# A change to a kernel

A Trainium2 kernel in raw Bass. Each change is traced through the code before it is run; then its result is given, and at the end why.

## The inputs

From the reference program:

~~~python
D_MODEL = 1024
BATCH = 1
SEQ = 256
DEPTH = 1
DEC_BATCH = 8
DEC_SEQ = 1
PAST_LEN = 2048
PAGE_SIZE = 128
D_MIX = D_MODEL
CONV_CH = D_MIX // 2
CONV_WIDTH = 31
GDN_HEADS = 4
GDN_DK = 128
GDN_DV = 128
GDN_QK = GDN_HEADS * GDN_DK
GDN_V = GDN_HEADS * GDN_DV
QKV_CH = 2 * GDN_QK + GDN_V
SHORT_CONV = 4
GDN_CHUNK = 64
N_MEM = 256
X_HEADS = 4
X_HEAD_DIM = D_MODEL // X_HEADS
N_EXPERTS = 32
TOP_K = 4
D_EXPERT = D_MODEL
SWIGLU_LIMIT = 7.0
SWIGLU_ALPHA = 1.702
NORM_EPS = 1e-6
OFF_QKV = 2 * CONV_CH
OFF_Z = OFF_QKV + QKV_CH
OFF_A = OFF_Z + GDN_V
OFF_B = OFF_A + GDN_HEADS
P_IN = OFF_B + GDN_HEADS
kernel_name = 'hymba_conformer_gdn_moe_step'
~~~

The reference program's inputs, by name, type and shape:

~~~text
x_prompt: float32 [1, 256, 1024]
mem_prompt: float32 [1, 256, 1024]
x_sample: float32 [8, 1, 1024]
state_conformer_conv: float32 [1, 8, 30, 512]
state_gdn_conv: float32 [1, 8, 3, 1536]
state_gdn: float32 [1, 8, 4, 128, 128]
cache_mem_k: float32 [1, 8, 256, 4, 256]
cache_mem_v: float32 [1, 8, 256, 4, 256]
w_in: float32 [1, 1024, 3080]
b_glu: float32 [1, 1024]
w_dw: float32 [1, 31, 512]
b_dw: float32 [1, 512]
ln_g: float32 [1, 512]
ln_b: float32 [1, 512]
w_sc: float32 [1, 4, 1536]
a_log: float32 [1, 4]
dt_bias: float32 [1, 4]
g_onorm: float32 [1, 128]
w_out: float32 [1, 1024, 1024]
g_mix: float32 [1, 1024]
g_xattn: float32 [1, 1024]
g_mem: float32 [1, 1024]
w_xq: float32 [1, 1024, 1024]
w_mk: float32 [1, 1024, 1024]
w_mv: float32 [1, 1024, 1024]
w_xo: float32 [1, 1024, 1024]
g_moe: float32 [1, 1024]
w_router: float32 [1, 1024, 32]
b_router: float32 [1, 32]
w_gu: float32 [1, 32, 1024, 2048]
b_gu: float32 [1, 32, 2048]
w_dn: float32 [1, 32, 1024, 1024]
b_dn: float32 [1, 32, 1024]
g_final: float32 [1024]
~~~

## The kernel

This version passes the check below. Parts that the changes do not touch are left out, as marked.

~~~python
import math
from contextlib import ExitStack
import concourse.bass as bass
from concourse import mybir
ALU = mybir.AluOpType
ACT = mybir.ActivationFunctionType
AX = mybir.AxisListType
F32 = mybir.dt.float32
I32 = mybir.dt.int32
U32 = mybir.dt.uint32
P = 128
def pre_moe_jobs(levels, sample_groups):
# ... lines 13 to 54 left out
def bass_hymba_step(nc, a, outs):
# ... lines 56 to 58 left out
    (y_prompt, y_sample, o_conf_p, o_short_p, o_gdn_p, o_mem_k, o_mem_v, o_conf_s, o_short_s, o_gdn_s) = outs
    TP = x_prompt.shape[1]
    TS = x_sample.shape[0]
    T = TP + TS
    D = x_prompt.shape[2]
    KT = D // P
    NT = TP // P
    H = st_gdn.shape[2]
    BH = TS * H
    E = w_gu.shape[1]
# ... lines 69 to 78 left out
    SLOTS = 64
    RANKED = SLOTS - x_sample.shape[0]
    EPS = 1e-6
    SCATTER_BANKS = (7, 6, 0, 1)
    ADD_ORDER = [4 * (n % 2) + n // 2 for n in range(8)]
    GROUP = 4
    NG = BH // GROUP
    ROWS = [(0, 0, P), (1, P, P), (2, TP, TS)]
    with ExitStack() as ctx:
        def sb(name, shape, dt=F32):
            t = ctx.enter_context(nc.sbuf_tensor(name, shape, dt))
            return t[tuple(slice(None) for _ in shape)]
        sems = {}
        def sem(name):
            if name not in sems:
                sems[name] = ctx.enter_context(nc.semaphore(name))
            return sems[name]
# ... lines 96 to 102 stand in the diff
            return bank[job(key) % 8]
        def open_bank(pe, key):
            n = job(key)
            if key not in TAIL and n >= 8:
                pe.wait_ge(sem(f"drained{n % 8}"), n // 8)
        def uses(key):
            n = job(key)
            if key in TAIL:
                return sum(1 for m in range(N_PRE) if m % 8 == n % 8) + 1
            return n // 8 + 1
        def filled(ins, key):
            ins.then_inc(sem(f"filled{job(key) % 8}"), 1)
# ... lines 115 to 118 left out
        def wait_drained(eng, *key):
            eng.wait_ge(sem(f"drained{job(key) % 8}"), uses(key))
        ring = sb("ring", [P, 12, 2048])
        region_m = sb("region_m", [P, 8192])
        region_p = sb("region_p", [P, 10560])
        scratch = ring[:, 8:12, :].rearrange("p s n -> p (s n)")
# ... lines 125 to 127 left out
        ident = sb("ident", [P, P])
        tri = sb("tri", [P, P])
        tri_strict = sb("tri_strict", [P, P])
        ones = sb("ones", [P, P])
        iota = sb("iota", [P, 2 * SLOTS])
        par = sb("par", [P, 2, P])
        xT = sb("xT", [P, KT, T])
        hT = sb("hT", [P, KT, T])
        mix = sb("mix", [P, KT, T])
        rn = sb("rn", [P, 2, T])
        folded = sb("folded", [P, T])
        fold = sb("fold", [P, E])
        sig = sb("sig", [P, 2, T])
        wab = sb("wab", [P, KT, E])
        iota_s = wab.rearrange("p k n -> p (k n)")[:, 0:2 * SLOTS]
        own_slot = wab.rearrange("p k n -> p (k n)")[:, 2 * SLOTS:2 * SLOTS + E]
        wr = sb("wr", [P, KT, E])
        br_bc = sb("br_bc", [P, E])
        small = sb("small", [P, 512])
        eps_t = sb("eps_t", [P, 4])
        inv_len = carve(region_m, 0, 2 * H * T, "p (f t) -> p f t", f=2 * H)
        x_tok = carve(region_m, 0, 3 * D, "p (t d) -> p t d", t=3)
        xn_tok = carve(region_m, 3 * D, 3 * D, "p (t d) -> p t d", t=3)
# ... lines 151 to 159 left out
        mix_sq = mix
        def tiles(base, at):
            return [carve(base, at + c * 512, 512, "p (h n) -> p h n", h=H) for c in range(NT)]
# ... lines 163 to 175 left out
        mem_tok = carve(region_p, 3204, 2 * D, "p (t d) -> p t d", t=2)
        mk_tok = carve(region_m, 4096, 2 * D, "p (t d) -> p t d", t=2)
        mv_tok = carve(region_m, 6144, 2 * D, "p (t d) -> p t d", t=2)
        qT = carve(region_p, 0, KT * T, "p (c t) -> p c t", c=KT)
        oT = carve(region_p, 2112, KT * T, "p (c t) -> p c t", c=KT)
        probs = carve(region_p, 4224, 2048, "p (t h m) -> p t h m", t=NT, h=XH)
        pT = carve(region_p, 6272, 2048, "p (h u t) -> p h u t", h=XH, u=2)
        q_bc = carve(region_p, 6272, 4096, "p (s n) -> p s n", s=4)
        kv = [v.rearrange("p (t d) -> p t d", t=2)
              for v in [ring[:, 8 + i, :] for i in range(4)] + [region_m[:, 4096:6144]]]
        NKV = len(kv)
        s_sc = sb("s_sc", [P, 2, BH])
# ... lines 188 to 192 left out
        s_prod = [carve(region_p, 2112 + 512 * m, 512) for m in range(2)]
        v_blocks = carve(region_p, 5252, 8 * P, "p (r n) -> p r n", r=8)
        s_pr = mix[0:BH, 0, 0:NMEM]
        q_s = mix[0:TS, 2:6, :].rearrange("p a b -> p (a b)")[:, 0:D]
        s_attn_rows = mix[:, 2:4, :].rearrange("p a b -> p (a b)")[:, 0:512]
# ... lines 198 to 204 stand in the diff
        lg_rep = carve(region_p, 3200, 3 * (E + 4), "p (t e) -> p t e", t=3)
        top8 = carve(region_p, 3328, 24, "p (t e) -> p t e", t=3)
        key8 = carve(region_p, 3360, 24, "p (t e) -> p t e", t=3)
        mask = carve(region_p, 3392, 3 * E, "p (t e) -> p t e", t=3)
        gate = carve(region_p, 3488, 3 * E, "p (t e) -> p t e", t=3)
        posm = carve(region_p, 3584, 3 * E, "p (t e) -> p t e", t=3)
        neg_top = carve(region_p, 3680, 4)
        gsum = carve(region_p, 3688, 4)
        cmax = carve(region_p, 3696, 8)
        sel = carve(region_p, 4000, 3 * SLOTS, "p (t s) -> p t s", t=3)
        gsel = carve(region_p, 4192, 3 * P, "p (t s) -> p t s", t=3)
        scat = carve(region_p, 4576, T)
        one_hot = carve(region_p, 4840, SLOTS)
        hg_rows = carve(region_p, 4904, 512)
        xg = carve(region_p, 5416, 512)
        xl = carve(region_p, 5928, 512)
        sg = carve(region_p, 6440, 512)
        act_rows = carve(region_p, 6952, 512)
        y_rows = carve(region_p, 7464, 512)
# ... lines 224 to 231 stand in the diff
        for name, n in (("mix", 8), ("xattn", 8), ("mem", 8), ("moe", 8), ("b_glu", 8),
                        ("b_dw", CF), ("ln_g", CF), ("ln_b", CF), ("onorm", 1), ("w_sc", SC * QF)):
            PR[name] = at
            at += n
        PAR_ROWS = at
# ... lines 237 to 282 left out
        def wslot(g):
            return ring[:, 2 * (g % 4):2 * (g % 4) + 2, :].rearrange("p s n -> p (s n)").rearrange(
                "p (k n) -> p k n", k=KT)
        block = ctx.enter_context(nc.Block())
        PIECES = 6
        NSLOT = 8
        UNROLL = 4
# ... lines 290 to 293 left out
        EXTRA = NSLOT
        extra = [v.rearrange("p a b -> p (a b)")[:, 0:2 * D] for v in (hT, mix)]
        def slot_of(n, first):
            return n if first and n <= EXTRA else (n - 1) % NSLOT
        def piece_slot(j):
            if j < 6:
                return ring[:, 2 * j:2 * j + 2, :].rearrange("p s n -> p (s n)")
            return region_m[:, 4096 * (j - 6):4096 * (j - 5)]
        def gu_rows(j, v):
            return extra[v] if j == EXTRA else piece_slot(j)[:, 2 * v * D:2 * (v + 1) * D]
        def landed(q, n):
            return 48 * q + 16 * ((n - 1) // NSLOT + 1)
        def landed_first(n):
            return 32 if n == EXTRA else 16 if n < EXTRA else 16 * ((n - 1) // NSLOT + 1)
        @block.sync
        def _(sp):
# ... lines 310 to 331 left out
            for g, (_, w, c0) in enumerate(GROUPS):
# ... lines 333 to 343 left out
                if g == 7:
# ... lines 345 to 349 left out
                    for c in range(NT):
# ... lines 351 to 359 left out
            for n in (0, 1, 4, 5, 6, 7, 2, 3):
# ... lines 361 to 369 left out
                sp.dma_start(piece_slot(n), piece_src(n // PIECES, n % PIECES)).then_inc(sem(f"piece{n}"), 16)
            for i in range(6):
                wait_filled(sp, "h_tok", i)
            wait_filled(sp, "s_attn_t")
            src = piece_src(EXTRA // PIECES, EXTRA % PIECES)
            for v in range(2):
                sp.dma_start(extra[v], src[:, 2 * v * D:2 * (v + 1) * D]).then_inc(sem(f"piece{EXTRA}"), 16)
            for n in range(EXTRA + 1, PIECES * UNROLL):
# ... lines 378 to 394 stand in the diff
            pool.memset(ident[:, :], 0.0)
            pool.memset(tri[:, :], 1.0)
            pool.memset(tri_strict[:, :], 1.0)
            pool.memset(masks, 0.0)
# ... lines 399 to 403 left out
            pool.iota(iota[:, :], [[0, 2], [1, SLOTS]], 1, 0, allow_small_or_imprecise_dtypes=True).then_inc(
                sem("const0"), 1)
            pool.wait_ge(sem("const0"), 1)
            pool.memset(iota[:, :].rearrange("p (u s) -> p u s", u=2)[:, :, RANKED:SLOTS], -1e6)
            pool.affine_select(out=ident[:, :], in_=ident[:, :], compare_op=ALU.not_equal, fill=1.0, base=0,
# ... lines 409 to 414 left out
            for j in range(4):
                ins = pool.tensor_copy(pick[:, j, :, :].rearrange("p k h -> p (k h)"), ident[:, 33 * j:33 * j + 29:4])
# ... lines 417 to 429 left out
            pool.dma_start(o_conf_s[0, :, 0:HC - 1, :], st_conf[0, :, 1:HC, :]).then_inc(sem("stores"), 16)
            pool.dma_start(o_short_s[0, :, 0:HS - 1, :], st_short[0, :, 1:HS, :]).then_inc(sem("stores"), 16)
            wait_filled(pool, "ab")
            pool.iota(own_slot, [[0, E]], RANKED + 1, 1, allow_small_or_imprecise_dtypes=True)
            pool.iota(iota_s, [[0, 2], [1, SLOTS]], 1, 0, allow_small_or_imprecise_dtypes=True).then_inc(
                sem("sample_slots"), 1)
            pool.wait_ge(sem("sample_slots"), 1)
            pool.memset(iota_s.rearrange("p (u s) -> p u s", u=2)[:, :, 0:RANKED], -1e6).then_inc(
# ... lines 438 to 454 left out
            for t in range(2):
                for hf in range(2):
                    wait_drained(pool, "mk", 2 * hf + t)
# ... lines 458 to 461 left out
            for b in range(TS):
                if b >= 4:
                    pool.wait_ge(sem("k_used"), b - 3)
                pool.dma_start(q_bc[:, b % 4, :], q_scratch[b:b + 1, :].to_broadcast([P, D])).then_inc(
# ... lines 466 to 469 left out
            for d in range(8):
                wait_drained(pool, "attn", d)
            wait_filled(pool, "s_attn", 1)
            pool.dma_start(bias_sb[0:E, :], b_gu[0, :, 0:D]).then_inc(sem("biases_in"), 16)
# ... lines 474 to 485 stand in the diff
                open_bank(pe, key)
                pe.wait_ge(sem(f"group{g % 4}"), 16 * (g // 4 + 1))
                w = wslot(g)
                for k in range(KT):
# ... lines 490 to 494 left out
            def token_sums(key, sq, s, copies):
                open_bank(pe, key)
                pe.wait_ge(sem(s), 1)
                for t in range(NT):
                    pe.matmul(ps(key)[:, 2 * t:2 * t + 2], sq[:, t * P:(t + 1) * P], ones[:, 0:2], start=True, stop=True)
                for j in range(copies):
                    m = pe.matmul(ps(key)[32 * j:32 * j + 32, 2 * NT:2 * NT + 2], sq[:, TP:TP + 32], ones[:, 0:2],
                                  start=True, stop=True)
                filled(m, key)
            def column_sums(key, sq, n, width):
                open_bank(pe, key)
                for i, k in enumerate(range(n)):
# ... lines 507 to 516 left out
            def fold_rows(key, src, n):
# ... lines 518 to 520 left out
                for t, r0, m in ROWS:
                    ins = pe.matmul(ps(key)[0:m, n * t:n * t + n], folded[:, r0:r0 + m], fold[:, 0:n], start=True,
# ... lines 523 to 525 left out
            def stay_busy(dst, n, r=4):
                for _ in range(n):
                    pe.matmul(dst[:, 0:r * P].rearrange("p (r n) -> p r n", r=r), ones[:, :],
                              ones[:, :].unsqueeze(1).to_broadcast([P, r, P]), start=True, stop=True)
            pe.wait_ge(sem("ones_set"), 1)
            for key in sorted(JOB, key=JOB.get):
# ... lines 532 to 535 left out
                if kind == "gmix":
# ... lines 537 to 539 left out
                    filled(pe.transpose(ps(key)[:, 0:8], rows[0:8, 0, :], ident[0:8, 0:8]), key)
                elif kind == "param":
# ... lines 542 to 545 left out
                    filled(pe.transpose(ps(key)[:, 0:n], rows[0:n, key[1], :], ident[0:n, 0:n]), key)
                elif kind in ("xn_t", "x_t"):
# ... lines 548 to 550 left out
                    for t, r0, m in ROWS:
                        if key == ("xn_t", 0):
                            pe.wait_ge(sem(f"xn{t}"), 1)
                        ins = pe.transpose(ps(key)[:, r0:r0 + m], rows_in[0:m, t, c * P:(c + 1) * P], ident[0:m, 0:m])
# ... lines 555 to 852 left out
                elif kind == "s_prob_t":
                    open_bank(pe, key)
                    pe.wait_ge(sem("s_probs"), 1)
                    for m in range(2):
                        ins = pe.transpose(ps(key)[:, m * BH:(m + 1) * BH], s_pr[:, m * P:(m + 1) * P],
                                           ident[0:BH, 0:BH])
# ... lines 859 to 874 left out
                elif kind == "s_attn_t":
                    open_bank(pe, key)
                    wait_drained(pe, "s_attn", 1)
                    for n in range(4):
                        ins = pe.transpose(ps(key)[:, n * P:(n + 1) * P], s_attn_rows[:, n * P:(n + 1) * P],
                                           ident[:, :])
# ... lines 881 to 894 left out
                elif kind == "h_tok":
                    t, hf = divmod(key[1], 2)
                    _, r0, m = ROWS[t]
                    open_bank(pe, key)
                    for u in range(4):
                        ins = pe.transpose(ps(key)[0:m, u * P:(u + 1) * P], hT[:, 4 * hf + u, r0:r0 + m], ident[:, :])
# ... lines 901 to 914 left out
            def halves(n, lhs, rhs0, rhs1, start, stop):
                for u, rhs in ((0, rhs0), (1, rhs1)):
                    ins = pe.matmul(bank[n][u * SLOTS:(u + 1) * SLOTS, :], lhs, rhs, start=start, stop=stop)
                return ins
            def gather(i, last):
                pe.wait_ge(sem("sel_ready"), i + 1)
                pe.wait_ge(sem("hg_rows_ready"), i + 1)
                for t, r0, m in ROWS[0:last + 1]:
                    ins = halves(2, sel[0:m, t, :], h_tok[0:m, t, 0:512], h_tok[0:m, t, 512:1024], t == 0, t == last)
                ins.then_inc(sem("gathered"), 1)
            def turn(n, dst_bank, s):
                for c in range(4):
                    ins = pe.transpose(bank[dst_bank][:, c * P:(c + 1) * P], n[:, c * P:(c + 1) * P], ident[:, :])
                ins.then_inc(sem(s), 1)
            def turn_gathered(i):
# ... lines 930 to 953 stand in the diff
                        pe.wait_ge(sem("scat_added"), 8 * i + (n - 2))
                    pe.matmul(bank[SCATTER_BANKS[n % 4]][:, 0:T], y_rows[u * SLOTS:(u + 1) * SLOTS, c * P:(c + 1) * P],
                              scat[u * SLOTS:(u + 1) * SLOTS, :], start=True, stop=True).then_inc(
                        sem("scattered"), 1)
            gather(0, 2)
            stay_busy(bank[4], 3, 1)
# ... lines 960 to 986 stand in the diff
                    n = PIECES * u + s
                    j = slot_of(n, first)
                    pe.wait_ge(sem(f"piece{j}"), landed_first(n) if first else landed(q, n))
                    w = piece_slot(j)
                    for v in range(4):
                        ins = halves(5, act_t[:, v, (s - 4) * SLOTS:(s - 3) * SLOTS],
                                     w[:, v * D:v * D + 512], w[:, v * D + 512:(v + 1) * D],
                                     False, s == 5 and v == 3)
# ... lines 995 to 1035 stand in the diff
                act.dma_start(dst, src).then_inc(sem(s), 16)
            load(rows[PR["mix"]:PR["mix"] + 8, 0, :], g_mix[0].rearrange("(c p) -> c p", p=P), "gmix_in")
            load(short_rows, st_short[0].rearrange("b j c -> (b j) c"), "short_in")
            load(dtb, dt_bias[0:1, :].to_broadcast([P, H]), "ab_par")
            load(alog, a_log[0:1, :].to_broadcast([P, H]), "ab_par")
# ... lines 1041 to 1053 left out
            def gain_and_square(kind, d, gain, sq, h_sem, sq_sem):
                wait_drained(act, kind, d)
                act.mul(hT[:, d, :], xT[:, d, :], pcol(gain, d)).then_inc(sem(h_sem), 1)
                act.activation(sq[:, d * T:(d + 1) * T], xT[:, d, :], ACT.Square).then_inc(sem(sq_sem), 1)
            def token_roots(key, n, dst, s, bias):
                wait_filled(act, *key)
                link(act.activation(dst[0:n, :], ps(key)[0:n, 0:6:2], ACT.Ln, bias=eps_t[0:n, 0:1], scale=1.0 / D))
                drained(act.activation(dst[0:n, :], dst[0:n, :], ACT.Exp, scale=-0.5, bias=bias), key)
# ... lines 1062 to 1068 left out
            link(act.activation(x_rs, x_ss, ACT.Ln, bias=eps_t[:, 0:1], scale=1.0 / D))
# ... lines 1070 to 1073 left out
            for c in range(1, 8, 2):
                wait_filled(act, "xn_t", c)
                drained(act.mul(hT[:, c, :], ps(("xn_t", c))[:, 0:T], pcol("mix", c)), ("xn_t", c))
# ... lines 1077 to 1091 left out
            def tail_g(j):
                wait_filled(act, "tail_g", j)
                drained(act.copy(tail_g_rows[j], ps(("tail_g", j))[0:HS + TS, :]), ("tail_g", j))
            for f in range(QF):
                wait_filled(act, "qkv", f)
                drained(act.copy(u_raw[:, f, HS:HS + T], ps(("qkv", f))[:, 0:T]), ("qkv", f))
                if f == 1:
                    softplus_parts()
                if 1 <= f <= 8:
                    wait_filled(act, "x_t", f - 1)
                    drained(act.copy(xT[:, f - 1, :], ps(("x_t", f - 1))[:, 0:T]), ("x_t", f - 1))
                if f in (6, 10):
                    tail_g(f // 4 - 1)
                if f == 4:
                    for j in range(2):
                        wait_filled(act, "conv_hist", j)
                        drained(act.copy(conv_hist[:, 2 * j:2 * j + 2].rearrange("p f b j -> p (f b j)"),
# ... lines 1109 to 1111 left out
            def z_copy(i):
                wait_filled(act, "z", i)
                drained(act.copy(zg[:, i, :], ps(("z", i))[:, 0:T]), ("z", i))
# ... lines 1115 to 1128 left out
            for c in range(NT):
                wait_filled(act, "beta_row", c)
                drained(act.copy(beta_row[c].rearrange("p h n -> p (h n)"), ps(("beta_row", c))[:, :]),
# ... lines 1132 to 1151 left out
            for key in order[JOB[("inv_t", 0, 0)]:JOB[("mk", 0)]]:
                if key[0] == "inv_x":
                    lv, c = key[1:]
                    wait_filled(act, *key)
                    drained(act.copy(inv_x[c].rearrange("p h n -> p (h n)"), ps(key)[:, :]), key)
# ... lines 1157 to 1160 left out
                elif key[0] == "tail_c":
                    wait_filled(act, "tail_c")
                    drained(act.copy(tail_rows[0:HC + TS, :], ps(("tail_c",))[0:HC + TS, :]), ("tail_c",))
                elif key[0] == "s_krow":
                    wait_filled(act, "s_krow")
                    drained(act.copy(k_row, ps(("s_krow",))[:, 0:P]), ("s_krow",))
                elif key[0] == "s_decay":
# ... lines 1168 to 1170 left out
                    drained(act.copy(s_beta, ps(("s_decay",))[:, BH:2 * BH]), ("s_decay",))
                elif key[0] == "s_read":
                    m = key[1]
                    wait_filled(act, "s_read", m)
                    drained(act.copy(s_prod[m], ps(("s_read", m))[:, :]), ("s_read", m))
# ... lines 1176 to 1178 left out
                elif key[0] == "v_new":
                    c = key[1]
                    wait_filled(act, "v_new", c)
                    drained(act.copy(v_new[c].rearrange("p h n -> p (h n)"), ps(("v_new", c))[:, :]), ("v_new", c))
# ... lines 1183 to 1192 left out
            for j in range(4):
                hf, t = divmod(j, 2)
                wait_filled(act, "mk", j)
                drained(act.mul(mk_tok[:, t, hf * 512:(hf + 1) * 512], ps(("mk", j))[:, :], m_rs[:, t:t + 1]),
                        ("mk", j))
            wait_drained(act, "s_rd")
            for h in range(H):
                wait_drained(act, "o_t", 1)
                act.activation(mix[:, h, :], mix[:, H + h, :], ACT.Square).then_inc(sem("o_sq"), 1)
            for h in range(H):
                wait_filled(act, "o_norm", h)
                drained(act.activation(mix[:, h, :], ps(("o_norm", h))[:, 0:T], ACT.Ln, bias=eps_t[:, 0:1],
# ... lines 1205 to 1207 left out
            act.activation(mix[:, 0:H, :], mix[:, 0:H, :], ACT.Exp, scale=-0.5).then_inc(sem("o_inv_root"), 1)
            def mv_copy(j):
                hf, t = divmod(j, 2)
                wait_filled(act, "mv", j)
                drained(act.mul(mv_tok[:, t, hf * 512:(hf + 1) * 512], ps(("mv", j))[:, :], m_rs[:, t:t + 1]),
                        ("mv", j))
            for j in range(4):
                wait_filled(act, "mk_t", j)
                drained(act.copy(mkT[:, 2 * j:2 * j + 2, :].rearrange("p a b -> p (a b)"), ps(("mk_t", j))[:, :]),
# ... lines 1217 to 1224 left out
            for f in range(CF):
                act.activation(mix[:, f, :], conv[:, f, :], ACT.Silu, scale=pcol("ln_g", f),
# ... lines 1227 to 1238 left out
            for d in range(8):
                wait_filled(act, "xq", d)
                drained(act.copy(qT[:, d, :], ps(("xq", d))[:, 0:T]), ("xq", d))
# ... lines 1242 to 1256 left out
            for t in range(2):
                for hp in range(2):
                    wait_filled(act, "prob_t", t, hp)
                    drained(act.copy(pT[:, 2 * hp:2 * hp + 2, :, t * P:(t + 1) * P],
# ... lines 1261 to 1263 left out
            drained(act.copy(s_attn_rows, ps(("s_attn", 0))[:, :]), ("s_attn", 0))
# ... lines 1265 to 1267 left out
            drained(act.copy(folded, ps(("logits",))[:, 0:T]), ("logits",))
            wait_filled(act, "moe_norm")
            link(act.activation(x3_rs[:, 0:2], ps(("moe_norm",))[:, 0:4:2], ACT.Ln, bias=eps_t[:, 0:1], scale=1.0 / D))
            link(act.activation(x3_rs[0:TS, 2:3], ps(("moe_norm",))[0:TS, 4:5], ACT.Ln, bias=eps_t[0:TS, 0:1],
                                scale=1.0 / D))
# ... lines 1273 to 1275 left out
            for i in range(6):
                t, hf = divmod(i, 2)
                m = ROWS[t][2]
                wait_filled(act, "h_tok", i)
                drained(act.mul(h_tok[0:m, t, hf * 512:(hf + 1) * 512].rearrange("p (s v q) -> p s v q", s=2, v=2),
                                ps(("h_tok", i))[0:m, :].rearrange("p (s q v) -> p s v q", s=2, v=2),
                                x3_rs[0:m, t:t + 1]), ("h_tok", i))
                if i == 3:
                    act.wait_ge(sem("top8"), 1)
# ... lines 1285 to 1293 stand in the diff
            def gathered_columns(i, n):
                act.wait_ge(sem("hg_t"), i + 1)
                act.copy(hg.rearrange("p c (u s) -> p (c u) s", u=2)[:, :, 0:n],
                         bank[3][:, :].rearrange("p (c s) -> p c s", s=SLOTS)[:, :, 0:n]).then_inc(sem("hg_ready"), 1)
# ... lines 1298 to 1317 stand in the diff
                link(act.activation(f_rs[0:m, t:t + 1], f_sum[0:m, t:t + 1], ACT.Ln, bias=eps_t[0:m, 0:1],
                                    scale=1.0 / D))
                act.activation(f_rs[0:m, t:t + 1], f_rs[0:m, t:t + 1], ACT.Exp, scale=-0.5).then_inc(sem("f_rs"), 1)
            def final_squares(t, hf):
                m = ROWS[t][2]
                i = 2 * t + hf
                wait_filled(act, "y_t", i)
# ... lines 1325 to 1328 left out
                act.activation(squared, ps(("y_t", i))[0:m, :],
# ... lines 1330 to 1340 left out
        def _(dve):
# ... lines 1342 to 1346 left out
            def add_squares(sq, k, s):
                dve.wait_ge(sem(f"{s}_sq"), k + 1)
                ins = dve.tensor_tensor(sq[:, 0:T], sq[:, 0:T], sq[:, k * T:(k + 1) * T], ALU.add)
# ... lines 1350 to 1358 left out
            dve.tensor_tensor_reduce(xn_tok[0:TS, 2, :], x_tok[0:TS, 2, :], x_tok[0:TS, 2, :], 1.0, 0.0, ALU.mult,
                                     ALU.add, x_ss[0:TS, 2:3]).then_inc(sem("x_ss"), 1)
            dve.wait_ge(sem("x1_in"), 16)
            dve.tensor_tensor_reduce(xn_tok[:, 1, :], x_tok[:, 1, :], x_tok[:, 1, :], 1.0, 0.0, ALU.mult, ALU.add,
# ... lines 1363 to 1375 left out
            for c in range(0, 8, 2):
                wait_filled(dve, "xn_t", c)
                drained(dve.tensor_scalar(hT[:, c, :], ps(("xn_t", c))[:, 0:T], pcol("mix", c), None, ALU.mult),
# ... lines 1379 to 1381 left out
            dve.tensor_reduce(fold, ident[:, :].rearrange("p (c n) -> p n c", n=E), AX.X, ALU.add).then_inc(
# ... lines 1383 to 1388 left out
            def decay_inputs():
# ... lines 1390 to 1396 left out
                dve.tensor_tensor(tt_, ab[:, :, 0:4], dtb.unsqueeze(1).to_broadcast([P, 3, H]), ALU.add).then_inc(
# ... lines 1398 to 1487 left out
            def conv_some(n):
                for f, j in conv_steps[:n]:
# ... lines 1490 to 1508 left out
                    else:
                        dve.tensor_scalar(sample, sample, pcol("b_dw", f), None, ALU.add).then_inc(
# ... lines 1511 to 1582 left out
            drained(dve.tensor_tensor(mix[:, H:2 * H, TP:T], s_o.rearrange("p (b h) -> p h b", b=TS),
                                      s_kq.rearrange("p (b h) -> p h b", b=TS), ALU.add), ("s_rd",))
            def o_rows(c):
                wait_filled(dve, "o_t", c)
                drained(dve.tensor_copy(mix[:, H:2 * H, c * P:(c + 1) * P], by_head(("o_t", c))), ("o_t", c))
# ... lines 1588 to 1615 left out
            dve.scalar_tensor_tensor(out=mix[:, H:2 * H, :], in0=mix[:, H:2 * H, :], scalar=pcol("onorm", 0),
                                     in1=mix[:, 0:H, :], op0=ALU.mult, op1=ALU.mult).then_inc(sem("o_scaled"), 1)
# ... lines 1618 to 1627 left out
            dve.tensor_tensor(mix[:, H:2 * H, :], mix[:, H:2 * H, :], zg, ALU.mult).then_inc(sem("mix_gdn"), 1)
            def add_to_x(kind, d):
                wait_filled(dve, kind, d)
                drained(dve.tensor_tensor(xT[:, d, :], xT[:, d, :], ps((kind, d))[:, 0:T], ALU.add), (kind, d))
# ... lines 1632 to 1685 left out
            drained(dve.tensor_tensor(s_attn_rows, s_attn_rows, ps(("s_attn", 1))[:, :], ALU.add), ("s_attn", 1))
# ... lines 1687 to 1690 left out
            for q in range(2):
                for e in range(2):
                    h = 2 * q + e
                    ins = dve.tensor_reduce(oT[:, 2 * h:2 * h + 2, TP:T], v[:, e, :, :, q, :, h].rearrange(
                        "p u m b -> p u b m"), AX.X, ALU.add)
            drained(ins, ("s_attn_t",))
            dve.memset(y_rows, 0.0).then_inc(sem("y_ready"), 1)
            dve.memset(hg_rows, 0.0).then_inc(sem("hg_rows_ready"), 1)
            dve.memset(hg, 0.0).then_inc(sem("hg_ready"), 1)
            dve.memset(xl, 0.0).then_inc(sem("gu_read"), 1)
            dve.memset(act_t, 0.0).then_inc(sem("scat_added"), 1)
# ... lines 1702 to 1708 left out
            link(dve.tensor_copy(sel[0:TS, 2, RANKED:SLOTS], ident[0:TS, 0:TS]))
# ... lines 1710 to 1713 left out
            for t, _, m in ROWS:
                ins = dve.scalar_tensor_tensor(out=lg[0:m, t, 0:E], in0=ps(("logits_t",))[0:m, t * E:(t + 1) * E],
                                               scalar=x3_rs[0:m, t:t + 1], in1=br_bc[0:m, :], op0=ALU.mult,
                                               op1=ALU.add)
# ... lines 1718 to 1728 left out
            dve.tensor_tensor(posm[:, 2, :], own_slot[:, :], mask[:, 2, :], ALU.mult)
            dve.wait_ge(sem("gate_exp"), 3)
            link(dve.tensor_tensor(gate, gate, mask, ALU.mult))
            link(dve.tensor_reduce(gsum[:, 0:3], gate, AX.X, ALU.add))
# ... lines 1733 to 1738 left out
            link(dve.scalar_tensor_tensor(out=posm[:, 0:2, :], in0=pp[:, 0:2 * E].rearrange("p (t e) -> p t e", t=2),
                                          scalar=1.0, in1=mask[:, 0:2, :], op0=ALU.add, op1=ALU.mult))
            drained(dve.tensor_reduce(cmax[:, 0:1], pp[:, 3 * E:4 * E], AX.X, ALU.max), ("position",))
# ... lines 1742 to 1744 left out
            def select(e, i):
                for t in range(2):
                    ins = dve.tensor_scalar(sel[:, t, :], iota[:, 0:SLOTS], posm[:, t, bass.ds(e, 1)], None,
                                            ALU.is_equal)
                ins.then_inc(sem("sel_ready"), 1)
            def select_gates(e, i):
                for t in range(3):
                    ins = dve.tensor_scalar(gsel[:, t, :], (iota, iota, iota_s)[t][:, :], posm[:, t, bass.ds(e, 1)],
                                            gate[:, t, bass.ds(e, 1)], ALU.is_equal, ALU.mult)
                ins.then_inc(sem("gsel_ready"), 1)
            def add_rows(i):
                for n in range(8):
                    d = ADD_ORDER[n]
                    dve.wait_ge(sem("scattered"), 8 * i + (n + 1))
                    dve.tensor_tensor(xT[:, d, :], xT[:, d, :], bank[SCATTER_BANKS[n % 4]][:, 0:T], ALU.add).then_inc(
                        sem("scat_added"), 1)
            def expert_column(e):
                dve.tensor_copy(one_hot, fold[:, bass.ds(e, 1)].to_broadcast([P, SLOTS])).then_inc(sem("one_hot"), 1)
            select(0, 0)
            expert_column(0)
            link(dve.tensor_scalar(posm[:, :, E - 1], posm[:, :, E - 1], float(RANKED), None, ALU.add))
            wait_drained(dve, "position")
            link(dve.tensor_scalar(cmax[:, 1:2], cmax[:, 0:1], float(RANKED), 1.0, ALU.is_gt, ALU.add))
            for b in range(2, 5):
                link(dve.scalar_tensor_tensor(out=cmax[:, b:b + 1],
                                              in0=cmax[:, 0:1], scalar=float(RANKED * b), in1=cmax[:, b - 1:b],
# ... lines 1771 to 1789 stand in the diff
                dve.wait_ge(sem("gu_read"), i + 2)
                dve.wait_ge(sem("glu_clipped"), i + 1)
                dve.scalar_tensor_tensor(out=xl, in0=xl, scalar=1.0, in1=xg, op0=ALU.add,
                                         op1=ALU.mult).then_inc(sem("glu_step"), 1)
                dve.wait_ge(sem("glu_step"), i + 1)
# ... lines 1795 to 1804 stand in the diff
                dve.wait_ge(sem("f_ss"), 2 * t + 2)
                dve.tensor_tensor(f_sum[0:m, t:t + 1], f_ss[0:m, 2 * t:2 * t + 1], f_ss[0:m, 2 * t + 1:2 * t + 2],
                                  ALU.add).then_inc(sem("f_sum"), 1)
            def final_rows(t):
                m = ROWS[t][2]
                dve.wait_ge(sem("f_rs"), t + 1)
                for hf in range(2):
                    key = ("y_t", 2 * t + hf)
                    drained(dve.scalar_tensor_tensor(out=y_out[0:m, t, hf * 512:(hf + 1) * 512], in0=ps(key)[0:m, :],
                                                     scalar=f_rs[0:m, t:t + 1], in1=g_bc[0:m, hf * 512:(hf + 1) * 512],
# ... lines 1815 to 1827 left out
def kernel(**inputs):
# ... lines 1829 to 1838 left out
    outs = [nc.dram_tensor(f"out_{i}", s, _mybir.dt.float32, kind="ExternalOutput").ap()
            for i, s in enumerate(_OUTS)]
# ... lines 1841 to 1843 left out
~~~

## The check

Each version is built for the chip and then run in the instruction-level simulator with its race detector on. The run must end, and the outputs must be finite and agree with the reference within bounds. A version can fail by a data race, a semaphore race, a deadlock, NaN or inf, wrong values, a read of memory that it has not written, or a refusal by the build. The simulator fills memory that was never written with NaN and refuses most reads of bytes that still belong to an earlier tile.

## Change 1, to the kernel above

~~~diff
--- before.py
+++ after.py
@@ -96,7 +96,7 @@
         bank = [ctx.enter_context(nc.psum_tensor(f"bank{i}", [P, 512], F32)) for i in range(8)]
         JOB = {key: n for n, key in enumerate(pre_moe_jobs(LEVELS, NG))}
         N_PRE = len(JOB)
-        TAIL = {("y_t", i): b for i, b in enumerate((2, 3, 4, 5, 7, 6))}
+        TAIL = {("y_t", i): b for i, b in enumerate((2, 3, 7, 4, 6, 0))}
         def job(key):
             return (N_PRE + (-N_PRE) % 8 + TAIL[key]) if key in TAIL else JOB[key]
         def ps(key):
@@ -198,7 +198,7 @@
         s_pT = mix[:, 6:8, :].rearrange("p a b -> p (a b)")[:, 0:2 * TS * BH].rearrange("p (m b c) -> p m b c", m=2, b=TS)
         x2_sq = carve(region_p, 2112, KT * T)
         x3_sq = carve(region_p, 0, KT * T)
-        g_bc = ring[:, 2 * ((24 - 4 - 1) % 8), 0:D]
+        g_bc = mix.rearrange("p a b -> p (a b)")[:, 0:D]
         h_tok = carve(region_p, 0, 3 * D, "p (t d) -> p t d", t=3)
         y_out = carve(region_p, 0, 3 * D, "p (t d) -> p t d", t=3)
         lg = carve(region_p, 3072, 3 * (E + 4), "p (t e) -> p t e", t=3)
@@ -224,8 +224,9 @@
         hg = carve(region_p, 7976, 512, "p (c m) -> p c m", c=4)
         act_t = carve(region_p, 8488, 512, "p (c m) -> p c m", c=4)
         bias_sb = carve(region_p, 9000, D)
-        n_items_i = sb("n_items_i", [P, 1], I32)
         n_quads_i = sb("n_quads_i", [P, 1], I32)
+        last_quad_i = sb("last_quad_i", [P, 1], I32)
+        last_item_i = sb("last_item_i", [P, 1], I32)
         q_scratch = nc.dram_tensor("q_scratch", (TS, D), F32, kind="Internal").ap()
         PR = {}
         at = 0
@@ -378,17 +379,22 @@
                 j = slot_of(n, True)
                 sp.wait_ge(sem("piece_used"), n - NSLOT if n <= 2 * NSLOT else n - NSLOT + 1)
                 sp.dma_start(piece_slot(j), piece_src(n // PIECES, n % PIECES)).then_inc(sem(f"piece{j}"), 16)
-            sp.wait_ge(sem("routed"), 2)
+            sp.wait_ge(sem("routed"), 3)
             nq = sp.value_load(n_quads_i[0:1, 0:1], min_val=E // UNROLL, max_val=5 * E // UNROLL)
-            n_items = sp.value_load(n_items_i[0:1, 0:1], min_val=E, max_val=5 * E)
             with sp.Fori(1, nq) as q:
                 e0 = (q * UNROLL) % E
                 for n in range(PIECES * UNROLL):
                     j = slot_of(n, False)
                     sp.wait_ge(sem("piece_used"), PIECES * UNROLL * q + (n - NSLOT + 1))
                     sp.dma_start(piece_slot(j), piece_src(e0 + n // PIECES, n % PIECES)).then_inc(sem(f"piece{j}"), 16)
-            sp.wait_ge(sem("gu_done"), n_items)
+            sp.wait_ge(sem("piece_used"), EXTRA + 1)
             sp.dma_start(g_bc, g_final.rearrange("(o n) -> o n", o=1).to_broadcast([P, D])).then_inc(sem("g_bc_in"), 16)
+            for t, r0, m in ROWS:
+                wait_drained(sp, "y_t", 2 * t)
+                wait_drained(sp, "y_t", 2 * t + 1)
+                dst = y_prompt[0, r0:r0 + P, :] if t < 2 else y_sample[:, 0, :]
+                sp.dma_start(dst, y_out[0:m, t, :]).then_inc(sem("y_stored"), 16)
+            sp.wait_ge(sem("y_stored"), 16 * 3)
         @block.gpsimd
         def _(pool):
             pool.memset(ones[:, :], 1.0).then_inc(sem("ones_set"), 1)
@@ -474,12 +480,6 @@
             pool.dma_start(bias_sb[E:2 * E, :], b_gu[0, :, D:2 * D]).then_inc(sem("biases_in"), 16)
             pool.dma_start(bias_sb[2 * E:3 * E, :], b_dn[0]).then_inc(sem("biases_in"), 16)
             pool.wait_ge(sem("stores"), 32)
-            for t, r0, m in ROWS:
-                wait_drained(pool, "y_t", 2 * t)
-                wait_drained(pool, "y_t", 2 * t + 1)
-                dst = y_prompt[0, r0:r0 + P, :] if t < 2 else y_sample[:, 0, :]
-                pool.dma_start(dst, y_out[0:m, t, :]).then_inc(sem("stores"), 16)
-            pool.wait_ge(sem("stores"), 16 * 5)
         @block.tensor
         def _(pe):
             def project(key, g, f, src, width, ready=None):
@@ -930,24 +930,23 @@
                 pe.wait_ge(sem("hg_rows_ready"), i + 2)
                 pe.wait_ge(sem("hg_ready"), i + 1)
                 turn(hg_rows, 3, "hg_t")
-            def turn_gates(i):
+            def turn_gates(i, n=6):
                 pe.wait_ge(sem("gsel_ready"), i + 1)
-                pe.wait_ge(sem("scat_added"), 8 * i + 1)
                 for t, r0, m in ROWS:
-                    ins = pe.transpose(bank[6][:, r0:r0 + m], gsel[0:m, t, :], ident[0:m, 0:m])
+                    ins = pe.transpose(bank[n][:, r0:r0 + m], gsel[0:m, t, :], ident[0:m, 0:m])
                 ins.then_inc(sem("scat_t"), 1)
             def add_bias(n, r, start, stop):
                 for u in range(2):
                     ins = pe.matmul(bank[n][u * SLOTS:(u + 1) * SLOTS, :], one_hot[r * E:(r + 1) * E, :],
                                     bias_sb[r * E:(r + 1) * E, u * 512:(u + 1) * 512], start=start, stop=stop)
                 return ins
-            def scatter(i, part, item):
+            def scatter(i, part):
                 if part == 0:
                     pe.wait_ge(sem("scat_sb"), i + 1)
                     pe.wait_ge(sem("y_ready"), i + 1)
                 for n in range(4 * part, 4 * part + 4):
                     u, c = n % 2, n // 2
-                    if n == 2 and item:
+                    if n == 2:
                         pe.wait_ge(sem("glu_clipped"), i + 1)
                         pe.wait_ge(sem("gu_read"), i + 2)
                     if n >= 4:
@@ -960,27 +959,26 @@
             turn_gathered(0)
             stay_busy(bank[4], 3, 1)
             pe.wait_ge(sem("biases_in"), 16 * 3)
-            def weights(q, u, first):
-                i = UNROLL * q + u
+            def place_free(i):
                 pe.wait_ge(sem("gu_read"), i + 1)
                 pe.wait_ge(sem("scat_added"), 8 * i + 1)
                 pe.wait_ge(sem("hg_ready"), i + 2)
-                for s in range(4):
-                    n = PIECES * u + s
-                    j = slot_of(n, first)
-                    pe.wait_ge(sem(f"piece{j}"), landed_first(n) if first else landed(q, n))
-                    for v in range(2):
-                        x_k = hg[:, 2 * (s % 2) + v, (s // 2) * SLOTS:(s // 2 + 1) * SLOTS]
-                        w = gu_rows(j, v)
-                        for g in range(2):
-                            ins = halves(g, x_k, w[:, g * D:g * D + 512], w[:, g * D + 512:(g + 1) * D],
-                                         s == 0 and v == 0, False)
-                    ins.then_inc(sem("piece_used"), 1)
+            def weights(q, u, first, s, stop=False):
+                n = PIECES * u + s
+                j = slot_of(n, first)
+                pe.wait_ge(sem(f"piece{j}"), landed_first(n) if first else landed(q, n))
+                for v in range(2):
+                    x_k = hg[:, 2 * (s % 2) + v, (s // 2) * SLOTS:(s // 2 + 1) * SLOTS]
+                    w = gu_rows(j, v)
+                    for g in range(2):
+                        ins = halves(g, x_k, w[:, g * D:g * D + 512], w[:, g * D + 512:(g + 1) * D],
+                                     s == 0 and v == 0, stop and v == 1 and g == 0)
+                ins.then_inc(sem("piece_used"), 1)
+            def biases(i, stop):
                 pe.wait_ge(sem("one_hot"), i + 1)
                 pe.wait_ge(sem("y_ready"), i + 1)
                 add_bias(5, 2, True, False)
-                add_bias(0, 0, False, True)
-                add_bias(1, 1, False, True).then_inc(sem("gu_done"), 1)
+                add_bias(0, 0, False, stop)
             def second_weights(q, u, first):
                 pe.wait_ge(sem("act_t_ready"), UNROLL * q + u + 1)
                 for s in range(4, 6):
@@ -995,41 +993,72 @@
                     ins.then_inc(sem("piece_used"), 1)
             def item(q, u, first):
                 i = UNROLL * q + u
-                weights(q, u, first)
+                place_free(i)
+                for s in range(4):
+                    weights(q, u, first, s)
+                biases(i, True)
+                add_bias(1, 1, False, True).then_inc(sem("gu_done"), 1)
                 turn_gates(i)
                 gather(i + 1, 1)
-                scatter(i, 0, True)
+                scatter(i, 0)
                 turn_gathered(i + 1)
                 pe.wait_ge(sem("act_ready"), i + 1)
                 turn(act_rows, 4, "act_turned")
-                scatter(i, 1, True)
+                scatter(i, 1)
                 second_weights(q, u, first)
             for u in range(UNROLL):
                 item(0, u, True)
-            pe.wait_ge(sem("routed"), 2)
-            n_items = pe.value_load(n_items_i[0:1, 0:1], min_val=E, max_val=5 * E)
-            nq = pe.value_load(n_quads_i[0:1, 0:1], min_val=E // UNROLL, max_val=5 * E // UNROLL)
-            with pe.Fori(1, nq) as q:
+            pe.wait_ge(sem("routed"), 3)
+            last_quad = pe.value_load(last_quad_i[0:1, 0:1], min_val=E // UNROLL - 1, max_val=5 * E // UNROLL - 1)
+            with pe.Fori(1, last_quad) as q:
                 for u in range(UNROLL):
                     item(q, u, False)
-            turn_gates(n_items)
-            scatter(n_items, 0, False)
-            scatter(n_items, 1, False)
-            pe.wait_ge(sem("hg_ready"), n_items + 2)
-            for n, d in enumerate(ADD_ORDER):
-                pe.wait_ge(sem("scat_added"), 8 * n_items + (n + 2))
-                hf, u = divmod(d, 4)
-                for t, r0, m in ROWS[0:NT]:
+            for u in range(UNROLL - 1):
+                item(last_quad, u, False)
+            u = UNROLL - 1
+            last = last_quad * UNROLL + u
+            def residual_rows(t, hf):
+                _, r0, m = ROWS[t]
+                for k in range(4):
+                    pe.matmul(ps(("y_t", 2 * t + hf))[0:m, k * P:(k + 1) * P], xT[:, 4 * hf + k, r0:r0 + m],
+                              ident[:, :], start=(k == 0), stop=False)
+            def scatter_rows(t, stop):
+                _, r0, m = ROWS[t]
+                for hf in range(2):
                     key = ("y_t", 2 * t + hf)
-                    ins = pe.transpose(ps(key)[:, u * P:(u + 1) * P], xT[:, d, r0:r0 + m], ident[:, :])
-                    if u == 3:
+                    ins = pe.matmul(ps(key)[0:m, :], scat[hf * SLOTS:(hf + 1) * SLOTS, r0:r0 + m],
+                                    y_rows[hf * SLOTS:(hf + 1) * SLOTS, :], start=False, stop=stop)
+                    if stop:
                         filled(ins, key)
-            t, r0, m = ROWS[NT]
+            place_free(last)
+            weights(last_quad, u, False, 0)
+            weights(last_quad, u, False, 1)
+            turn_gates(last)
             for hf in range(2):
-                key = ("y_t", 2 * t + hf)
-                for u in range(4):
-                    ins = pe.transpose(ps(key)[0:m, u * P:(u + 1) * P], xT[:, 4 * hf + u, r0:r0 + m], ident[:, :])
-                filled(ins, key)
+                residual_rows(0, hf)
+            weights(last_quad, u, False, 2)
+            for hf in range(2):
+                residual_rows(1, hf)
+            biases(last, False)
+            weights(last_quad, u, False, 3, True)
+            add_bias(1, 1, False, True).then_inc(sem("gu_done"), 1)
+            pe.wait_ge(sem("scat_sb"), last + 1)
+            scatter_rows(0, False)
+            scatter_rows(1, False)
+            residual_rows(2, 0)
+            pe.wait_ge(sem("glu_clipped"), last + 1)
+            pe.wait_ge(sem("gu_read"), last + 2)
+            pe.wait_ge(sem("act_ready"), last + 1)
+            turn(act_rows, 1, "act_turned")
+            residual_rows(2, 1)
+            scatter_rows(2, False)
+            second_weights(last_quad, u, False)
+            turn_gates(last + 1, 1)
+            pe.wait_ge(sem("scat_sb"), last + 2)
+            pe.wait_ge(sem("y_ready"), last + 2)
+            pe.wait_ge(sem("y_half"), 1)
+            for t in range(3):
+                scatter_rows(t, True)
         @block.scalar
         def _(act):
             def load(dst, src, s):
@@ -1285,9 +1314,9 @@
                     for t2 in range(3):
                         act.activation(gate[:, t2, :], lg[:, t2, 0:E], ACT.Exp, bias=neg_top[:, t2:t2 + 1]).then_inc(
                             sem("gate_exp"), 1)
-            def scatter_matrix(i):
+            def scatter_matrix(i, n):
                 act.wait_ge(sem("scat_t"), i + 1)
-                act.copy(scat, bank[6][:, 0:T]).then_inc(sem("scat_sb"), 1)
+                act.copy(scat, bank[n][:, 0:T]).then_inc(sem("scat_sb"), 1)
             def gathered_rows(i):
                 act.wait_ge(sem("gathered"), i + 1)
                 act.copy(hg_rows, bank[2][:, :]).then_inc(sem("hg_rows_ready"), 1)
@@ -1298,20 +1327,29 @@
             act.preload_act_table(ACT.Sigmoid)
             gathered_rows(0)
             gathered_columns(0, SLOTS)
-            act.wait_ge(sem("routed"), 2)
-            n_items = act.value_load(n_items_i[0:1, 0:1], min_val=E, max_val=5 * E)
-            with act.Fori(0, n_items) as i:
-                scatter_matrix(i)
+            act.wait_ge(sem("routed"), 3)
+            last = act.value_load(last_item_i[0:1, 0:1], min_val=E - 1, max_val=5 * E - 1)
+            def sigmoid(i):
                 act.wait_ge(sem("glu_clipped"), i + 1)
                 act.activation(sg, xg, ACT.Sigmoid, scale=1.702).then_inc(sem("sigmoid"), 1)
+            def act_columns(i, n):
+                act.wait_ge(sem("act_turned"), i + 1)
+                act.copy(act_t.rearrange("p c m -> p (c m)"), bank[n][:, :]).then_inc(sem("act_t_ready"), 1)
+            with act.Fori(0, last) as i:
+                scatter_matrix(i, 6)
+                sigmoid(i)
                 gathered_rows(i + 1)
                 gathered_columns(i + 1, RANKED)
-                act.wait_ge(sem("act_turned"), i + 1)
-                act.copy(act_t.rearrange("p c m -> p (c m)"), bank[4][:, :]).then_inc(sem("act_t_ready"), 1)
+                act_columns(i, 4)
                 act.wait_ge(sem("piece_used"), PIECES * i + PIECES)
                 act.copy(y_rows, bank[5][:, :]).then_inc(sem("y_ready"), 1)
-            scatter_matrix(n_items)
+            scatter_matrix(last, 6)
+            sigmoid(last)
             ln_exp_table()
+            act_columns(last, 1)
+            scatter_matrix(last + 1, 1)
+            act.wait_ge(sem("piece_used"), PIECES * last + PIECES)
+            act.copy(y_rows[:, 0:256], bank[5][:, 0:256]).then_inc(sem("y_ready"), 1)
             def final_root(t):
                 m = ROWS[t][2]
                 act.wait_ge(sem("f_sum"), t + 1)
@@ -1771,19 +1809,10 @@
                                               op0=ALU.is_gt, op1=ALU.add))
             dve.tensor_scalar(n_quads_i[:, :], cmax[:, 4:5], float(E // UNROLL), None, ALU.mult).then_inc(
                 sem("routed"), 1)
-            dve.tensor_scalar(n_items_i[:, :], cmax[:, 4:5], float(E), None, ALU.mult).then_inc(sem("routed"), 1)
-            dve.wait_ge(sem("routed"), 2)
-            n_items = dve.value_load(n_items_i[0:1, 0:1], min_val=E, max_val=5 * E)
-            with dve.Fori(0, n_items) as i:
-                prev = (i + (E - 1)) % E
-                nxt = (i + 1) % E
-                select_gates(prev, i)
-                dve.wait_ge(sem("gsel_ready"), i + 1)
-                dve.tensor_scalar(posm[:, :, bass.ds(prev, 1)], posm[:, :, bass.ds(prev, 1)], -float(RANKED), None,
-                                  ALU.add).then_inc(sem("pos_moved"), 1)
-                dve.wait_ge(sem("pos_moved"), i + 1)
-                dve.wait_ge(sem("gathered"), i + 1)
-                select(nxt, i + 1)
+            for dst, n in ((last_quad_i, E // UNROLL), (last_item_i, E)):
+                dve.tensor_scalar(dst[:, :], cmax[:, 4:5], float(n), -1.0, ALU.mult, ALU.add).then_inc(
+                    sem("routed"), 1)
+            def activate(i):
                 dve.wait_ge(sem("gu_done"), i + 1)
                 dve.tensor_scalar(xg, bank[0][:, :], 7.0, None, ALU.min).then_inc(sem("glu_clipped"), 1)
                 dve.tensor_scalar(xl, bank[1][:, :], 7.0, -7.0, ALU.min, ALU.max).then_inc(sem("gu_read"), 1)
@@ -1795,10 +1824,26 @@
                 dve.wait_ge(sem("sigmoid"), i + 1)
                 dve.tensor_tensor(act_rows.rearrange("p (v q) -> p q v", v=4), xl.rearrange("p (q v) -> p q v", v=4),
                                   sg.rearrange("p (q v) -> p q v", v=4), ALU.mult).then_inc(sem("act_ready"), 1)
+            dve.wait_ge(sem("routed"), 3)
+            last = dve.value_load(last_item_i[0:1, 0:1], min_val=E - 1, max_val=5 * E - 1)
+            with dve.Fori(0, last) as i:
+                prev = (i + (E - 1)) % E
+                nxt = (i + 1) % E
+                select_gates(prev, i)
+                dve.wait_ge(sem("gsel_ready"), i + 1)
+                dve.tensor_scalar(posm[:, :, bass.ds(prev, 1)], posm[:, :, bass.ds(prev, 1)], -float(RANKED), None,
+                                  ALU.add).then_inc(sem("pos_moved"), 1)
+                dve.wait_ge(sem("pos_moved"), i + 1)
+                dve.wait_ge(sem("gathered"), i + 1)
+                select(nxt, i + 1)
+                activate(i)
                 expert_column(nxt)
                 add_rows(i)
-            select_gates((n_items + (E - 1)) % E, n_items)
-            add_rows(n_items)
+            select_gates(E - 2, last)
+            activate(last)
+            select_gates(E - 1, last + 1)
+            dve.wait_ge(sem("piece_used"), PIECES * last + PIECES)
+            dve.tensor_copy(y_rows[:, 256:512], bank[5][:, 256:512]).then_inc(sem("y_half"), 1)
             dve.wait_ge(sem("g_bc_in"), 16)
             def final_sum(t):
                 m = ROWS[t][2]
~~~

### Trace

1. The hunks in order.
 - `TAIL`: banks of `y_t` 0..5 go from 2,3,4,5,7,6 to 2,3,7,4,6,0.
 - `g_bc`: moves from a ring slot to the first D columns of `mix`.
 - Counters: `n_items_i` goes; `last_quad_i` and `last_item_i` come.
 - sync: `routed` 3, `g_bc` load behind `piece_used`, and the three y stores under `y_stored`. gpsimd loses those stores.
 - tensor: `turn_gates` takes a bank and loses a wait. `weights` is split into `place_free`, `weights`, `biases`. The last item is peeled with `residual_rows` and `scatter_rows` into `y_t` banks.
 - scalar: `scatter_matrix` takes a bank, the last item is peeled, and half of `y_rows` is copied.
 - vector: `activate` is factored out, the last item is peeled, and the other half of `y_rows` is copied under `y_half`.

2. Counters. With c the block count in `cmax[:, 4:5]` (1..5), `n_quads`=8c, `last_quad`=8c-1, `last_item`=32c-1. For c=1: 8, 7, 31, and 4*7+3=31 agrees with `last = last_quad * UNROLL + u`. The bounds 7..39 and 31..159 fit. `routed` receives 1+2=3, and every reader waits for 3. SP's `Fori(1, nq)` loads quads 1..7; PE runs quads 1..6 in the loop and 7 peeled. Piece uses total 6*32=192, and `PIECES * last + PIECES`=192. Closed.

3. Does the final vector code pick the right experts? Old trip 31 had prev=30; `select_gates(E - 2, last)` is the same. The old epilogue had (32+31)%32=31; `select_gates(E - 1, last + 1)` agrees. The dropped decrement touched column 30, which nothing reads later. `gsel_ready` reaches 32 and then 33, as `turn_gates(31)` and `turn_gates(32)` require. The second write of `gsel` follows the `gu_done` 32 wait in `activate`; PE increments that after `turn_gates(31)`, and the Trainium skill's tensor engine page says matmuls complete in program order. Closed.

4. `place_free(31)`: `gu_read` is 1 from the memset plus 31, so 32. `scat_added` is 1+8*31=249, the value waited for. `hg_ready` is memset 1, first copy 2, then 31 loop copies: 33=last+2. The gather of item 31 is issued in `item(7, 2)`: `sel_ready` has 1+31=32, as needed. `one_hot` has 1+31=32. `y_ready` has 1+31=32. All are met.

 For items up to `last`, the removed `scat_added` wait in `turn_gates` is the same 8i+1 that `place_free(i)` performs earlier on PE; `turn_gates(last + 1, 1)` has no `place_free` of its own and writes bank 1, which step 6 takes up. Closed.

5. Does each `y_t` bank come free before `residual_rows` opens it?
 - Bank 2: `turn_gathered(31)` waited for `hg_rows_ready` 33, after ACT's read.
 - Bank 3: `hg_ready` 33 follows `gathered_columns(31)`.
 - Bank 7: `scat_added` 249 follows DVE's last add.
 - Bank 4: `second_weights` of item 30 waited for `act_t_ready` 31.
 - Bank 6: `pe.wait_ge(sem("scat_sb"), last + 1)` precedes `residual_rows(2, 0)`.
 - Bank 0: `glu_clipped` 32 precedes `residual_rows(2, 1)`.
 All are ordered.

6. Bank 1 is reused twice. `gu_read` last+2=33 covers DVE's read of `bank[1]` before `turn(act_rows, 1, ...)`. `second_weights` waits for `act_t_ready` 32, which is ACT's copy out of bank 1, before `turn_gates(last + 1, 1)` writes it. The `scat` overwrite follows `scat_t` 33, so PE has finished `scatter_rows(2, False)`. `scat_sb` 33 then gates the last reads. Closed.

7. Accumulation bits. `residual_rows` uses `start=(k == 0)` and then three writes to other columns without start. The PSUM page says start clears the whole 2 KiB bank in the written quadrants, and a clear bit means overwrite. So columns 128..511 are overwritten even over old data, and the following `scatter_rows` adds everywhere. For t=2, m=8: the single quadrant 0 is used throughout. No other start touches these banks afterwards. Bank 0's expert group closes at s=3, v=1, g=0 with stop; bank 1's closes with `add_bias(1, 1, False, True)`. Bank 5 starts in `biases(last, False)` before the second weights add. Closed.

8. Values. `xT` after `add_rows(30)` holds items through 29, because `scatter(i)` adds item i-1. `scatter_rows(.., False)` uses gates 31 and `y_rows` of item 30; the True pass uses gates 32 and item 31. The `ADD_ORDER` mapping gives d=4u+c, so half u of `y_rows` is D columns 512u onward, matching bank 2t+hf. Shapes: `scat` [64,m] and `y_rows` [64,512] give [m,512], one bank. `xT` [128,m] with `ident` gives [m,128]. Adjacent `hf` row tiles go to different banks. Closed.

9. `y_rows` halves. ACT writes 0:256 and increments `y_ready` to 33; DVE writes 256:512 and increments `y_half` to 1. PE waits for both. Both writers wait for `piece_used` 192, which follows all earlier PE reads of `y_rows`. No bytes are shared.

 Can the two engines read bank 5 together? `bank[5][:, 0:256]` on ACT and `bank[5][:, 256:512]` on DVE are ordered by nothing between them. The PSUM page states that ScalarE and VectorE reads in one bank and quadrant collide on the chip even at disjoint columns. As byte accesses they are reads of different words, hence no data hazard. In time ACT first needs `turn_gates(32)` and the `scatter_matrix(last + 1, 1)` copy. By the page's formulas DVE's copy takes about (120+256)/0.96=392 ns, and ACT's preceding copy about (172+264)/1.2=363 ns plus three transposes and a semaphore trip. Overlap is therefore small or absent, but it is not excluded. This stays open as a hazard.

10. `g_bc` in `mix`. `extra[1]` is `mix`, holding half of piece 8. `sp.wait_ge(sem("piece_used"), EXTRA + 1)` is 9, incremented after piece 8's matmuls; later quads use `slot_of(n, False)` and never the extra slot. DVE waits for `g_bc_in` 16. The definition of `squared` is left out, so its location is not judged.

11. Stores. Pool keeps `stores` 32, and SP takes three y stores: 3*16=48=`16 * 3`. Each store waits for both drained halves, and `uses` derives counts from the new bank numbers. `y_out` overlays `h_tok`, whose last gather is long complete.

12. Cycles? ACT's last steps need `act_turned` 32, which PE gives after `act_ready` 32, which DVE gives after `sigmoid` 32. `scat_t` 33 needs `gsel_ready` 33, which DVE reaches after `activate(31)`. PE then waits for `y_ready` 33 and `y_half`, both fed by `piece_used` 192. No loop forms.

13. Weighing: counts, banks, accumulation bits and values agree. The riskiest new access is the paired read of bank 5, whose byte ranges are disjoint and whose common start is closed by `piece_used` `PIECES * last + PIECES`; a bank conflict there is the one fault left possible. The expected result is a pass, and a bank conflict is the runner-up.

Verdict before the run: it passes the check (chance of passing: 70 in 100).

### Result

The version failed with a data race.

~~~text
PsumBankConflict: PSUM bank conflict (core 0): Activation READ(bank5) and the earlier DVE READ(bank5) both use PSUM bank 5, partitions 0-31, and nothing orders them: the earlier instruction is DVE instruction #1252 and engine Activation is only synchronized with DVE instructions through #1251.
Prior Instruction I-5503 : DVE TensorCopy wait:S[piece_used]>=R[DVE_tmp_5500] out=[dt.float32@region_p_set+7720:[[10560, 128], [1, 256]]] in=[dt.float32@bank5_set+256:[[512, 128], [1, 256]]]  update:S[y_half]++1
Current Instruction I-4248 : ACT TensorCopy wait:S[piece_used]>=R[Activation_tmp_4245] out=[dt.float32@region_p_set+7464:[[10560, 128], [1, 256]]] in=[dt.float32@bank5_set:[[512, 128], [1, 256]]]  update:S[y_ready]++1
~~~

## Trying a fix

Step 9 found this fault: the reads of bank 5 that "nothing orders". The earlier one is DVE's `y_half` copy (I-5503, columns from 256); the current one is Activation's `y_ready` copy (I-4248, columns from 0). Both cover partitions 0-31. A repair must separate quadrants or add order; splitting by partitions keeps two parallel copies.

~~~diff
--- before.py
+++ after.py
@@ -1350,5 +1350,5 @@
             scatter_matrix(last + 1, 1)
             act.wait_ge(sem("piece_used"), PIECES * last + PIECES)
-            act.copy(y_rows[:, 0:256], bank[5][:, 0:256]).then_inc(sem("y_ready"), 1)
+            act.copy(y_rows[0:SLOTS, :], bank[5][0:SLOTS, :]).then_inc(sem("y_ready"), 1)
             def final_root(t):
                 m = ROWS[t][2]
@@ -1844,5 +1844,5 @@
             select_gates(E - 1, last + 1)
             dve.wait_ge(sem("piece_used"), PIECES * last + PIECES)
-            dve.tensor_copy(y_rows[:, 256:512], bank[5][:, 256:512]).then_inc(sem("y_half"), 1)
+            dve.tensor_copy(y_rows[SLOTS:P, :], bank[5][SLOTS:P, :]).then_inc(sem("y_half"), 1)
             dve.wait_ge(sem("g_bc_in"), 16)
             def final_sum(t):
~~~

Activation now takes partitions 0-63 and DVE 64-127, so the bank-5 reads share no quadrant, and the two writes still cover `y_rows` exactly. `SLOTS` is 64, no semaphore count changes, and PE still waits for both copies. The risks are a check that treats a whole bank as one unit, although the message names partitions 0-31, and a later fault in the left-out final lines, such as `squared` overlapping `g_bc`. A pass is likelier. Chance of passing: 84 in 100.

The patched version passed the check.

The run confirms that a split by quadrant passes the check; it was not run on a chip. The patch cures the fault: the copies share no quadrant, and no order is added. It gives up the column split, so each engine copies 512 columns on half the partitions. "A repair must separate quadrants or add order" is too narrow: one engine could also read the whole bank. No fault from `squared` or `g_bc` showed.

## Why change 1 failed

By the PSUM page, two engines may not use one bank and quadrant unordered, even for reads of disjoint columns. Before the change, one engine alone read bank 5 after each item, in ACT's `act.copy(y_rows, bank[5][:, :])`, so no second reader had to be ordered.

On a chip, overlapping reads raise `PSUM_COLLISION` and mostly return wrong data, by the PSUM page. ACT first waits for `scat_t` and copies `scat`, so the reads may miss each other in time. Nothing guarantees that; not run on a chip.

The trace in hindsight. Step 9 reached the right pair and cited the right rule, then went wrong in how it weighed it. It wrote "reads of different words, hence no data hazard" and estimated 392 ns against 363 ns plus transposes. A race check asks for an ordering edge, and a duration supplies none. The step left the pair open as a hazard, yet the verdict gave a pass 70 in 100.

Step 13 then said that the pair's "common start is closed by `piece_used`". A wait shared by both readers orders them after PE only, so it closes nothing between them. The printed code showed it: no ACT wait names `y_half`, and DVE has no wait on the last `y_ready` before its copy.

The counts recomputed from steps 2 to 4 hold: 31, 192, 249 and 33. The bank handovers in steps 5 and 6 also hold. The patched version is consistent with those steps, since it leaves their lines alone.

To carry over. When a change splits the evacuation of one PSUM bank between ScalarE and VectorE, look for semaphores that order one reader after the other, directly or through another engine, or for a split by 32-partition quadrants. A common wait on the producer, disjoint columns and estimated times do not replace it.
